# A change to a kernel

A Trainium2 kernel in raw Bass. Each change is traced through the code before it is run; then its result is given, and at the end why.

## The inputs

From the reference program:

~~~python
D_MODEL = 1024
BATCH = 1
SEQ = 256
DEPTH = 2
N_MEM = 256
N_MIXERS = 2
D_MIX = D_MODEL
XA_HEADS = 4
XA_HEAD_DIM = D_MODEL // 16
D_XA = XA_HEADS * XA_HEAD_DIM
D_TOK = D_MIX - D_XA
CONV_WIDTH = 3
ML_HEADS = 4
ML_HEAD_DIM = D_TOK // ML_HEADS
ML_CHUNK = 64
QK_CONV_WIDTH = 4
D_FF = 256 * int(math.ceil(8 * D_MODEL / 3 / 256))
LN_EPS = 1e-5
DEEPNORM_ALPHA = (2.0 * DEPTH) ** 0.25
DEEPNORM_BETA = (8.0 * DEPTH) ** -0.25
N_CONV_LAYERS = (DEPTH + 1) // 2
N_MLSTM_LAYERS = DEPTH // 2
D_IN_CONV = 3 * D_TOK + D_XA
D_IN_MLSTM = 4 * D_TOK + 2 * ML_HEADS + D_XA
DEPTH_2 = 1
CHUNK = 64
MAX_STREAM_CHUNKS = 64
POOL_WINDOWS = (2, 4, 8, 16)
POOL_GROUPS = len(POOL_WINDOWS)
D_POOL = D_MODEL // 2
POOL_GW = D_POOL // POOL_GROUPS
D_CONV = D_MODEL // 2
CONV_WIDTH_2 = 31
N_HEADS = 8
QK_NOPE = 64
QK_ROPE = 32
V_HEAD = 64
Q_LORA = 384
KV_LORA = 256
ROPE_THETA = 10000.0
Q_BLOCK = 128
N_BRANCH = 3
OFF_CONV = D_POOL
OFF_Q = OFF_CONV + 2 * D_CONV
N_EXPERTS = 16
def setup_inputs(seed=0):
    out = dict(first_inputs(seed))
    for name, value in second_inputs(seed + 1).items():
        if name != "x":
            out[name + "_2"] = value
    return out
def setup_inputs(seed=0):
    import zlib
    import numpy as np
    out = dict(_drawn_inputs(seed))
    spreads = {}
    factors = {'head_norm_g': 4.162,
     'b_gate_2': 2.727,
     'conv_b_2': 3.393,
     'conv_ln_g_2': 3.398,
     'conv_ln_b_2': 8.0,
     'q_norm_g_2': 8.0,
     'kv_norm_g_2': 4.369,
     'ln2_b_2': 2.796,
     'pool_scale_2': 5.841}
    for name, (base, spread) in spreads.items():
        noise = np.random.default_rng([zlib.crc32(name.encode()), seed]).standard_normal(out[name].shape)
        drawn = base * np.exp(spread * noise) if base else spread * noise
        out[name] = jnp.asarray(drawn.astype(out[name].dtype))
    for name, factor in factors.items():
        out[name] = (out[name] * factor).astype(out[name].dtype)
    return out
~~~

## The kernel

This version passes the check below. Parts that the changes do not touch are left out, as marked.

~~~python
import collections
import math
from contextlib import ExitStack
import numpy as np
import concourse.bass as bass
from concourse import mybir
from concourse.alu_op_type import AluOpType as ALU
D = 1024
T = 256
FF = 2816
NEXP = 16
NG = 4
# ... lines 13 to 22 left out
    def ffn(gate, up, down, gi, ui, di, chunks, up0, late=None):
# ... lines 24 to 33 left out
    def rows(name, idx, blocks, n0, n1, step=2):
# ... lines 35 to 103 left out
POFF = {}
# ... lines 105 to 112 left out
AR = 10500
class Signal:
    def __init__(self, sem, step=1):
        self.sem, self.step, self.value, self.after, self.dry = sem, step, 0, {}, True
    def up(self, *events):
        self.value += self.step
        for event in events:
            self.after[event] = self.value
        return self.sem, self.step
    def at(self, *event):
        return self.sem, self.after.get(event, self.step) if self.dry else self.after[event]
# ... lines 124 to 126 left out
        self.after[event] = self.value
# ... lines 128 to 133 left out
    def wait_ge(self, sem, value):
        if self.met.get(id(sem), 0) < value:
            self.e.wait_ge(sem, value)
            self.met[id(sem)] = value
# ... lines 138 to 171 left out
def blocks(ap, n):
    return ap.rearrange("p (b n) -> p b n", n=n)
def flat3(z):
    return z.rearrange("p b n -> p (b n)")
def part_cuts(t):
    kb = t[3] - t[2]
    return [0, kb // 2, kb] if tile_width(t) > 512 and kb > 1 else [0, kb]
class Arena:
    def __init__(self, ar, at=0):
        self.ar, self.at = ar, at
    def take(self, n):
        self.at += n
        assert self.at <= AR, self.at
        return self.ar[:, self.at - n:self.at]
def program(nc, A, out):
    f32, f32r, i32 = mybir.dt.float32, mybir.dt.float32r, mybir.dt.int32
    ACT = mybir.ActivationFunctionType
    X = mybir.AxisListType.X
    ctx = ExitStack()
    with ctx:
        def sb(name, shape, dt=f32):
            return ctx.enter_context(nc.sbuf_tensor(name, shape, dt))
        def sem(name):
            return ctx.enter_context(nc.semaphore(name))
        raw = [sb(f"raw{i}", [128, TILE]) for i in range(NR)]
        whi = [sb(f"whi{i}", [128, TILE], f32r) for i in range(NS)]
# ... lines 198 to 205 stand in the diff
        hhi = sb("hhi", [128, 2, 2, T], f32r)
        hlo = sb("hlo", [128, 2, 2, T], f32r)
        gb = sb("gb", [128, 2, D])
        par = sb("par", [128, NPAR])
        brow = sb("brow", [128, 24])
        kT = sb("kT", [128, 2, 2, T])
        vm = sb("vm", [128, 2, 2, T])
        rsum = sb("rsum", [128, 2, 2])
        nmu = sb("nmu", [128, 2])
        dev = sb("dev", [128, 2])
        ve = sb("ve", [128, 2])
        rstd = sb("rstd", [128, 2])
        mhalf = sb("mhalf", [128, 8])
        posi = sb("posi", [128, 2], i32)
        cs = sb("cs", [128, 2, 2, 16])
        gsel = sb("gsel", [128, 2, T], f32r)
        tsel = sb("tsel", [128, 2, T], f32r)
        ar = sb("ar", [128, AR])
        bank_t = [ctx.enter_context(nc.psum_tensor(f"psw{i}", [128, 512], f32)) for i in range(4)]
        bank_t += [ctx.enter_context(nc.psum_tensor(f"psy{i}", [128, 512], f32)) for i in range(4)]
        def P(name, a=0, b=None):
            lo, hi = POFF[name]
            return par[:, lo + a:(hi if b is None else lo + b)]
# ... lines 229 to 247 left out
        expert0 = next(i for i, t in enumerate(tiles) if t[0] == "exp_w_up_2")
        offs = offs[:-1] + offs[expert0:-1]
        tiles = tiles + tiles[expert0:]
        more0 = next(i for i, t in enumerate(tiles) if t[0] == "w_router_2") + 5
        slot, prior = [], []
        for i in range(len(tiles)):
            slot.append(i % NR if i < more0 else NR + i - more0 if i < more0 + 2 else slot[i - NR - 2])
            prior.append(i - NR if NR <= i < more0 else None if i < more0 + 2 else i - NR - 2)
        place = {}
        def emptied(key):
            for s in (act, dve, act2, dve2):
# ... lines 259 to 264 stand in the diff
        cw = first.take(2 * 16 * 4).rearrange("p (s t n) -> p s t n", s=4, t=2)
        posf = first.take(2)
        cosA = cs[:, 0, :, :]
        sinA = cs[:, 1, :, :]
        raw_t = [raw[i][:, :] for i in range(NR)]
        class Memory:
            def __init__(self, arena, qT, pbuf):
                self.qT, self.pbuf = qT, pbuf.rearrange("p (h t n) -> p h t n", h=4, t=2)
                self.pT = [arena.take(2 * T).rearrange("p (m n) -> p m n", m=2) for _ in range(2)]
                self.mx, self.sm, self.ri = arena.take(8), arena.take(8), arena.take(8)
        ob_m = r[:, :, 768:1024]
        arena = Arena(ar)
        qT0 = arena.take(2 * T).rearrange("p (b n) -> p b n", b=2)
        cb = arena.take(2 * T)
        cz = [arena.take(2 * 258).rearrange("p (b n) -> p b n", b=2) for _ in range(2)]
        cacc = [arena.take(2 * T).rearrange("p (b n) -> p b n", b=2) for _ in range(2)]
        m0 = Memory(arena, qT0, arena.take(8 * T))
        cwt = P("conv_w").rearrange("p (b w) -> p b w", w=3)
        arena = Arena(ar)
        qT1 = arena.take(2 * T).rearrange("p (b n) -> p b n", b=2)
        hn = arena.take(768)
        sel = arena.take(512)[0:4].rearrange("p (h n) -> p h n", h=4)
        gs = arena.take(5 * T).rearrange("p (s n) -> p s n", s=5)[0:4]
# ... lines 288 to 293 left out
        qk = [[arena.take(2 * T).rearrange("p (b n) -> p b n", b=2)[0:96] for _ in range(2)], [hf[0:96, s, :, :] for s in range(2)]]
# ... lines 295 to 304 left out
        gin = ar[:, 0:2 * D]
        arena = Arena(ar)
        va_s = ar[:, 0:1024].rearrange("p (t h n) -> p t h n", t=2, h=8)
# ... lines 308 to 310 left out
        hfl = hf[:, :, :, :].rearrange("p a b n -> p (a b n)")
# ... lines 312 to 315 left out
        up_wsum = ar[:, arena.at - 4 * 272:arena.at + 4 * 272]
# ... lines 317 to 323 left out
        more = arena.take(2 * T)
        qf = arena.take(2 * 768).rearrange("p (t h n) -> p t h n", t=2, h=8)
        kf = r[:, :, 0:768].rearrange("p t (h n) -> p t h n", h=8)
        mg = arena.take(8 * T)
        mgb = mg.rearrange("p (b n) -> p b n", b=8)
        G0 = [mg[:, 512 * j:512 * j + 512] for j in range(4)]
        G1 = [flat3(z[:, s, :, :]) for z in (vm, hf) for s in range(2)]
        G2 = [gb[:, s, 512 * h:512 * h + 512] for s in range(2) for h in range(2)]
        gate_t = (G0, G1, G2)
        qkT = [r[0:96, :, 768:1024], blocks(up_wsum[0:96, 1536:2048], 256)]
# ... lines 334 to 341 left out
        pp = blocks(ar[:, 0:2 * D], D)
        arena = Arena(ar, 2 * D)
        pbc = arena.take(NG * T).rearrange("p (e n) -> p e n", e=NG)
# ... lines 345 to 351 left out
        affT = arena.take(T)[0:16]
# ... lines 353 to 357 left out
        s_of = blocks(flat3(hhi[:, 0, :, :]), 128)[0:NG]
# ... lines 359 to 364 left out
        y_hi, y_lo = [flat3(z[:, 1, :, :]) for z in (hhi, hlo)]
        tok_hi, tok_lo = [z[:, :, :].rearrange("p b n -> p (b n)").rearrange("p (t d) -> p t d", t=2) for z in (mhi, mlo)]
        hT_first = [blocks(flat3(z[:, 0, :, :]), 128) for z in (hhi, hlo)]
        hT_last = [z[:, 0:4, 0:128] for z in (xhi, xlo)]
        y_last = [flat3(z[:, 0, :, :]) for z in (hhi, hlo)]
# ... lines 370 to 378 left out
        def tile_views(i):
            t = tiles[i]
            w, n = tile_width(t), t[5] - t[4]
            return blocks(whi[i % NS][:, 0:w], n), blocks(wlo[i % NS][:, 0:w], n)
# ... lines 383 to 389 left out
        def tensor(e):
# ... lines 391 to 393 left out
            def mm(o, l, rr, start, stop):
                return e.matmul(o, l, rr, start=start, stop=stop)
            def tr(o, i, n):
                return e.transpose(o, i, ident[0:n, 0:n])
            class Tile:
                def __init__(self, name, n0=None, made=wlo_made):
                    self.i = i = st["tile"]
                    t = tiles[i]
                    assert t[0] == name and (n0 is None or t[4] == n0), (t, name, n0)
                    st["tile"] += 1
                    self.kb, self.k0, self.n, self.made, self.cuts = t[3] - t[2], t[2], t[5] - t[4], made, part_cuts(t)
                    self.hi, self.lo = tile_views(i)
                def wait(self, k):
                    need.wait_ge(*self.made.at(self.i, sum(k >= c for c in self.cuts[1:])))
                def used(self):
                    return ("tile", self.i)
            def claim(b, *key):
                if b in holder:
                    need.wait_ge(*emptied(holder[b]))
                holder[b] = key
                place[key] = bank_t[b]
                return bank_t[b]
            def bank(*key):
                st["bank"] += 1
                return claim((st["bank"] - 1) % 4, *key)
            def x_rows(n, t=None):
                def wait(k):
                    for t_ in range(2) if t is None else [t]:
                        need.wait_ge(*dve.at("xT", n, k // 4, t_))
                return wait
            def cols(o, w, c0, m, hi, lo, wait):
                for k in range(w.kb):
                    w.wait(k)
                    wait(k)
                    wh, wl = w.hi[:, k, c0:c0 + m], w.lo[:, k, c0:c0 + m]
                    mm(o, wh, hi[:, k, :], k == 0, False)
                    mm(o, wh, lo[:, k, :], False, False)
                    ins = mm(o, wl, hi[:, k, :], False, k == w.kb - 1)
                return ins
            def pair(key, w, hi, lo, wait, m=128):
                b = bank(*key)
# ... lines 435 to 440 stand in the diff
                        w.wait(k)
                        wait(k0 + k)
                        lh, ll = hi[:, k0 + k, 128 * t:128 * t + 128], lo[:, k0 + k, 128 * t:128 * t + 128]
                        st_, en = start and k == 0, stop and k == w.kb - 1
                        for o, c0, c1 in outs:
                            mm(o, lh, w.hi[:, k, c0:c1], st_, False)
                        for o, c0, c1 in outs:
                            mm(o, lh, w.lo[:, k, c0:c1], False, False)
                        for o, c0, c1 in outs:
                            ins = mm(o, ll, w.hi[:, k, c0:c1], False, en)
                    if i < len(done):
                        ins.then_inc(*pe.up(*done[i]))
            def big_rows(tag, name, ntile, hi, lo, wait, splits=((0, 512), (512, 1024)), n0=None, hook={}, tail=False, opened=None):
# ... lines 454 to 456 left out
                for group in row_groups(ntile, tail, opened):
                    begun = opened and group[0] == 0
                    ws = opened["w"] if begun else [Tile(name, n0) for _ in group]
                    for t in range(1 if begun else 0, 2):
                        for j, w in zip(group, ws):
                            stop = j == ntile - 1
                            done = [[("y", tag, t, i)] for i in range(2)] if stop else [[]]
                            done[-1] += [w.used()] if t else []
                            rows_of(w, t, hi, lo, w.k0, outs[t], j == 0, stop, lambda k, j=j: wait(j, k), done if stop or t else ())
# ... lines 466 to 468 left out
            def open_take():
                return [Tile("ffn_w_gate"), Tile("ffn_w_up")]
            def open_half(f, ws, t, wait):
                b = bank("open", f, t)
                for i, w in enumerate(ws):
                    done = ([("bank", ("open", f, t))] if i else []) + ([w.used()] if t else [])
                    rows_of(w, t, xhi, xlo, 0, [(b[:, 256 * i:256 * i + 256], 0, 256)], True, True, wait, [done] if done else ())
            def open_turn(f):
                b = bank("openT", f)
                for t in range(2):
                    need.wait_ge(*dve.at("openh", f, t))
                for ff in range(2):
                    for t in range(2):
                        ins = tr(b[:, 256 * ff + 128 * t:256 * ff + 128 * t + 128], hf[:, 0, t, 128 * ff:128 * ff + 128], 128)
                ins.then_inc(*pe.up(("bank", ("openT", f))))
            def ffn(f, n, opened=None):
                pend, y = [], []
                wait_x = x_rows(n)
                def outs(t):
                    return [(y[2 * t + i][:, :], 512 * i, 512 * i + 512) for i in range(2)]
                def down(w, t, c, done=()):
                    s = c % 2
                    rows_of(w, t, hhi[:, s, :, :], hlo[:, s, :, :], 0, outs(t), c == 0, c == CHUNKS - 1,
                            lambda k: need.wait_ge(*dve.at("hlo", f, c)), done)
                for c in range(CHUNKS):
# ... lines 494 to 504 stand in the diff
                        down(w, 0, d)
                        down(w, 1, d, [[("down", f, d), w.used()]])
                    pend.append(c)
                ws = [Tile("ffn_w_down"), Tile("ffn_w_down")]
                for t in range(2):
                    down(ws[0], t, pend[0], [[ws[0].used()]] if t else ())
                    down(ws[1], t, pend[1], [[("y", ("ffn", f), t, 0)], [("y", ("ffn", f), t, 1)] + ([ws[1].used()] if t else [])])
            def turned(n, t):
                for q in range(2):
                    b = bank("turn", n, t, q)
                    need.wait_ge(*dve.at("x", n, t, q))
                    for k in range(4):
                        kb = 4 * q + k
                        ins = tr(b[:, 128 * k:128 * k + 128], x[:, t, 128 * kb:128 * kb + 128], 128)
# ... lines 519 to 521 left out
            def memory_keys(l):
                pair(("keys", l), Tile("w_kv_mem", 0), mhi, mlo, mem_ready(l))
            def memory_values(l):
                w, b = Tile("w_kv_mem", 256), bank("values", l)
                for t in range(2):
                    rows_of(w, t, mhi, mlo, 0, [(b[:, 256 * t:256 * t + 256], 0, 256)], True, True, mem_ready(l),
                            [[("bank", ("values", l)), w.used()]] if t else ())
            def score(l, h):
# ... lines 530 to 534 left out
                for t in range(2):
                    ins = mm(b[:, 256 * t:256 * t + 256], qT[s:s + 64, blk, 128 * t:128 * t + 128], kT[s:s + 64, l, blk, :], True, True)
# ... lines 537 to 544 left out
            def value(l, h):
# ... lines 546 to 548 left out
                for t in range(2):
                    for m in range(2):
                        c = 256 * t + 64 * h
                        ins = mm(o[:, c:c + 64], p2[:, m, 128 * t:128 * t + 128], vm[:, l, m, 64 * h:64 * h + 64], m == 0, m == 1)
# ... lines 553 to 562 left out
            def conv_mixer():
                pair(("q", 0), Tile("w_in_conv", 2304), xhi, xlo, x_rows(1))
# ... lines 565 to 567 left out
                for j in range(3):
                    for i, part in enumerate((1, 2, 0)):
                        pair(("conv", part, j), Tile("w_in_conv", 768 * part + 256 * j), xhi, xlo, x_rows(1))
                        steps.pop(0)()
            def mlstm_mixer():
                w, b = Tile("w_in_mlstm", 3072), bank("gates")
                for i in range(2):
                    ins = cols(b[0:4, 256 * i:256 * i + 256], w, 4 * i, 4, xhi, xlo, x_rows(4))
                ins.then_inc(*pe.up(("bank", ("gates",)), w.used()))
                pair(("q", 1), Tile("w_in_mlstm", 3080), xhi, xlo, x_rows(4))
# ... lines 578 to 585 left out
                def weights(h):
# ... lines 587 to 589 left out
                    mm(b[:, 0:256], sel[:, h, :], g_AA, True, True).then_inc(*pe.up(("bank", ("decay", h))))
                def attend(h):
# ... lines 592 to 595 left out
                    for f in range(2):
                        mm(b[:, 0:256], k_[:, f, 0:128], q_[:, f, :], f == 0, f == 1)
                    for f in range(2):
                        ins = mm(b[:, 256:384], k_[:, f, 128:256], q_[:, f, 128:256], f == 0, f == 1)
                    ins.then_inc(*pe.up(("bank", ("attend", h))))
                def states(h):
# ... lines 602 to 606 left out
                    mm(b[:, 0:193], s_[:, 0:128], va_l[:, 0, h, 0:193], True, True)
                    mm(b[:, 256:449], s_[:, 128:256], va_l[:, 0, h, 0:193], True, False)
                    ins = mm(b[:, 256:449], s_[:, 256:384], va_l[:, 1, h, 0:193], False, True)
                    ins.then_inc(*pe.up(("bank", ("states", h))))
                splits = ((0, 384), (384, 768))
                big_rows("v", "w_in_mlstm", 4, xhi, xlo, lambda j, k: x_rows(4)(k), splits, 1536,
# ... lines 613 to 616 left out
                for h in range(4):
                    for part in range(2):
                        pair(("head", h, part), Tile("w_in_mlstm", 768 * part + 192 * h), xhi, xlo, x_rows(4), m=96)
                        steps.pop(0)()
                big_rows("o", "w_in_mlstm", 4, xhi, xlo, lambda j, k: x_rows(4)(k), splits, 2304,
# ... lines 622 to 681 left out
            for i, wdt in ((0, 512), (1, 256)):
                w = Tile("w_uq_2", 512 * i)
                for t in range(2):
                    rows_of(w, t, mhi[:, 4:7, :], mlo[:, 4:7, :], 0, [(y[2 * t + i][:, 0:wdt], 0, wdt)], True, True,
                            lambda k: need.wait_ge(*dve.at("latT", 1, 1)), [[("uq", i), w.used()]] if t else ())
            y = [bank("y", "ukv", j) for j in range(4)]
            w = Tile("w_ukv_2")
            for t in range(2):
                rows_of(w, t, hhi[:, 0, :, :], hlo[:, 0, :, :], 0, [(y[2 * t + i][:, :], 512 * i, 512 * i + 512) for i in range(2)], True, True,
                        lambda k: need.wait_ge(*dve.at("latT", 1, 1)), [[("y", "ukv", t, 0)], [("y", "ukv", t, 1)] + ([w.used()] if t else [])])
            gate = {"n": 0}
            def gate_half():
# ... lines 694 to 699 left out
                ins.then_inc(*pe.up(("bank", ("gate", n, j, f)), *([w.used()] if f else [])))
            def project(name, hi, lo, wait, banks):
                for j in range(2):
                    w = Tile(name, 512 * j)
                    for f in range(4):
                        blk = 4 * j + f
                        ins = cols(banks[blk // 2][:, 256 * (blk % 2):256 * (blk % 2) + 256], w, 128 * f, 128, hi, lo, wait)
                    ins.then_inc(*pe.up(("projected", name, j), w.used()))
# ... lines 708 to 740 left out
            def values(h):
# ... lines 742 to 749 left out
                mm(o[1][:, 64 * h:64 * h + 64], p[:, 256:384], va_s[:, 1, h, :], False, True).then_inc(*pe.up(("values", h)))
# ... lines 751 to 779 left out
            mm(b[:, 0:256], ones, dg, True, True).then_inc(*pe.up(("bank", ("rstd",))))
# ... lines 781 to 789 left out
            for t in range(2):
                for n in range(2):
                    b = bank("ple", t, n)
                    rows_of(w, t, hhi[:, 0, :, :], hlo[:, 0, :, :], 0, [(b[:, :], 512 * n, 512 * n + 512)], True, True,
                            lambda k: need.wait_ge(*dve.at("pT")), [[("bank", ("ple", t, n))] + ([w.used()] if t and n else [])])
            turned(7, 1)
            w, b = Tile("w_router_2", 0), bank("router")
            cols(b[0:16, 0:256], w, 0, 16, xhi, xlo, x_rows(7)).then_inc(*pe.up(("bank", ("router",)), w.used()))
# ... lines 798 to 803 left out
            def placing():
# ... lines 805 to 807 left out
                mm(b[:, 0:4], earlier, gk[:, 0, :], True, True)
                mm(b[:, 4:8], earlier, gk[:, 1, :], True, False)
                mm(b[:, 4:8], allone, gk[:, 0, :], False, True)
                mm(b[:, 8:12], allone, gk[:, 0, :], True, False)
                mm(b[:, 8:12], allone, gk[:, 1, :], False, True).then_inc(*pe.up(("bank", ("places",))))
            def spread():
# ... lines 814 to 818 left out
                for e2 in range(NG // 2):
# ... lines 820 to 822 left out
                    for q in range(2):
                        ins = mm(b[:, 256 * q:256 * q + 256], s_of[:, 2 * e2 + q, :], posT, True, True)
                    ins.then_inc(*pe.up(("bank", ("spread", e2))))
            big_rows("pleg", "ple_gate_2", 4, xhi, xlo, lambda j, k: x_rows(7)(k), hook={0: route, 2: placing, 3: spread})
            def experts(v, s):
                def part(p, q, z, src):
# ... lines 829 to 832 left out
                    for k in range(2):
                        c = 128 * (2 * q + k)
                        for t in range(2):
                            ins = mm(b[:, 256 * k:256 * k + 256], src[:, t, c:c + 128], gsel[:, t, :], t == 0, t == 1)
                    ins.then_inc(*s.pe.up(("bank", ("gather", v, p, q, z)), ("picked", p)))
                def weights(p):
# ... lines 839 to 841 left out
                    for i in range(2):
                        c = 8 * p + 4 * i
                        for t in range(2):
                            ins = mm(b[:, 4 * i:4 * i + 4], gsel[:, t, 128 * i:128 * i + 128].bitcast(f32), wgt[:, t, c:c + 4], t == 0, t == 1)
# ... lines 846 to 849 left out
                def up(ex):
                    bg, bu = bank("egate", v, ex), bank("eup", v, ex)
                    c0 = 128 * (ex // 4 % 2)
                    for j in range(4):
                        w = Tile("exp_w_up_2", made=s.wlo_made)
                        for k in range(w.kb):
                            kk = w.k0 + k
                            w.wait(k)
                            for z in range(2):
                                need.wait_ge(*s.act.at("gx", ex // 8, 2 * (kk // 4) + 1, z))
                            lh, ll = xhi[:, kk, c0:c0 + 128], xlo[:, kk, c0:c0 + 128]
                            for b, c in ((bg, 0), (bu, 512)):
                                mm(b[:, :], lh, w.hi[:, k, c:c + 512], kk == 0, False)
                            for b, c in ((bg, 0), (bu, 512)):
                                mm(b[:, :], lh, w.lo[:, k, c:c + 512], False, False)
                            for b, c in ((bg, 0), (bu, 512)):
                                ins = mm(b[:, :], ll, w.hi[:, k, c:c + 512], False, kk == 7)
                        ins.then_inc(*s.pe.up(w.used(), *([("up", ex)] if j == 3 else [])))
                def turn_h(ex):
                    hs = flat3(hf[:, ex % 2, :, :])
                    b = bank("hT", v, ex)
                    need.wait_ge(*s.dve.at("h", ex))
                    for k in range(4):
                        ins = tr(b[:, 128 * k:128 * k + 128], hs[:, 128 * k:128 * k + 128], 128)
                    ins.then_inc(*s.pe.up(("bank", ("hT", v, ex))))
                def down(ex, n):
                    c, key = ex // 4, ("ey", v, ex // 4, n)
                    y = claim(4 + 2 * (c % 2) + n, *key) if ex % 4 == 0 else place[key]
                    w = Tile("exp_w_down_2", 512 * n, made=s.wlo_made)
                    hT_hi, hT_lo = hT_of(ex)
                    need.wait_ge(*s.dve.at("hT", ex))
                    for k in range(4):
                        w.wait(k)
                        mm(y[:, :], hT_hi[:, k, :], w.hi[:, k, :], ex % 4 == 0 and k == 0, False)
                        mm(y[:, :], hT_hi[:, k, :], w.lo[:, k, :], False, False)
                        ins = mm(y[:, :], hT_lo[:, k, :], w.hi[:, k, :], False, ex % 4 == 3 and k == 3)
                    ins.then_inc(*s.pe.up(("edown", ex, n), w.used()))
                def scatter(c, n):
                    yh, yl = y_of(c, n)
                    need.wait_ge(*s.dve.at("T", c))
                    need.wait_ge(*s.dve.at("ysplit", c, n))
                    for t in range(2):
                        b = claim(4 + (2 * t + n if c == NG - 1 else 2 * ((c + 1 + n) % 2) + t), "back", v, c, n, t)
                        mm(b[:, :], tsel[:, c % 2, 128 * t:128 * t + 128], yh, True, False)
                        ins = mm(b[:, :], tsel[:, c % 2, 128 * t:128 * t + 128], yl, False, True)
# ... lines 895 to 897 left out
                for ex in range(NEXP + 1):
# ... lines 899 to 906 left out
                    if ex:
                        down(ex - 1, 0)
# ... lines 909 to 912 left out
                    if ex:
                        down(ex - 1, 1)
# ... lines 915 to 931 left out
        def scalar(e):
            need = Need(e)
            def took(key):
                return ("empty", key)
            def copy(o, i, **k):
                return e.activation(o, i, ACT.Copy, **k)
            def round_tile(i):
# ... lines 939 to 942 left out
                for n in range(len(part_cuts(t)) - 1):
                    c0, c1 = part_cols(i, n)
                    need.wait_ge(*(half_in if i == 0 and n else raw_in[slot[i]]).at("raw", i))
                    copy(whi[i % NS][:, c0:c1], raw_t[slot[i]][:, c0:c1]).then_inc(*made.up((i, n)))
            w = Stream(round_tile, main_tiles)
            def from_bank(key, o, i, *events, **k):
                need.wait_ge(*pe.at("bank", key))
                copy(o, i(place[key]), **k).then_inc(*act.up(took(key), *events))
            def flat(b):
                return b[:, :]
            def open_silu(f):
                for t in range(2):
                    need.wait_ge(*pe.at("bank", ("open", f, t)))
# ... lines 956 to 962 stand in the diff
                    if opened and c == 0:
                        open_silu(f)
                        continue
# ... lines 966 to 983 stand in the diff
                for q in qs:
                    need.wait_ge(*pe.at("bank", ("turn", n, t, q)))
                    copy(xhi[:, 4 * q:4 * q + 4, 128 * t:128 * t + 128],
                         blocks(place["turn", n, t, q][:, :], 128)).then_inc(*act.up(("xhi", n, q, t)))
            def square(n, t):
                need.wait_ge(*act.now())
                need.wait_ge(*dve.at("nmu", n, t))
                e.activation(hfl, r[:, t, :], ACT.Square, bias=nmu[:, t:t + 1],
                             accum_out=dev[:, t:t + 1]).then_inc(*act.up(("sq", n, t)))
            def mem_round(l):
                need.wait_ge(*mem_in.at("memT", l))
                for q in range(4):
                    copy(mhi[:, 2 * q:2 * q + 2, :], memT[:, 2 * q:2 * q + 2, :]).then_inc(*act.up(("memhi", l, q)))
# ... lines 997 to 1016 left out
            def finish(l):
                need.wait_ge(*pe.at("bank", ("mixedT", l)))
                copy(mhi[:, 6:8, :], blocks(place["mixedT", l][:, :], 256)).then_inc(*act.up(("mixhi", l, 0)))
            def conv_mixer():
# ... lines 1021 to 1023 left out
                for j in range(3):
# ... lines 1025 to 1034 left out
                    copy(mhi[:, 2 * j:2 * j + 2, :], cacc[j % 2]).then_inc(*act.up(("mixhi", 0, 1 + j)))
            def mlstm_mixer():
# ... lines 1037 to 1052 left out
                def head(h, part):
# ... lines 1054 to 1058 left out
                    copy(zp[part][:, :, 3:259], blocks(b[0:96, :], 256)).then_inc(*act.up(("zp", h, part)))
                    if h > 1:
                        need.wait_ge(*pe.at("bank", ("attend", h - 2)))
                    for f in range(2):
                        blk = 8 * part + 2 * h + f
                        ins = copy(q_[:, f, :], b[0:96, 256 * f:256 * f + 256], scale=qwt[0:96, blk, 3:4])
                        ins.then_inc(*act.up(("tap3", h, part, f), *([took(("head", h, part))] if f else [])))
                def head_silu(h, part):
                    q_ = qk[h % 2][part]
                    need.wait_ge(*dve.at("taps", h, part))
                    e.activation(q_, q_, ACT.Silu).then_inc(*act.up(("qk", h, part)))
                def states(h):
                    b = place["states", h]
                    need.wait_ge(*dve.at("den", h))
                    for t in range(2):
                        copy(hb[:, t, h, :], b[:, 256 * t:256 * t + 192],
                             scale=den[:, 1, h, t:t + 1]).then_inc(*act.up(("hb", h, t), *([took(("states", h))] if t else [])))
                w.rows(4, {0: decays, 1: lambda: (score(1, 0), score(1, 1)), 2: lambda: score(1, 2), 3: lambda: score(1, 3)})
                for t in range(2):
                    need.wait_ge(*pe.at("y", "v", t, 1))
                    for i in range(2):
                        copy(va_l[:, t, 2 * i:2 * i + 2, 0:192],
                             blocks(place["y", "v", 2 * t + i][:, 0:384], 192)).then_inc(*act.up(took(("y", "v", 2 * t + i)), ("va",)))
# ... lines 1082 to 1096 left out
            def mlstm_turned():
                for q in range(3):
                    need.wait_ge(*pe.at("bank", ("headT", q)))
                    copy(mhi[:, 2 * q:2 * q + 2, :], blocks(place["headT", q][:, :], 256)).then_inc(*act.up(("mixhi", 1, 1 + q)))
# ... lines 1101 to 1111 left out
            copy(xhi[:, 0:4, :], xTr[:, 0:4, :]).then_inc(*act.up(("xhi", 0, 0, 0), ("xhi", 0, 0, 1)))
            w.upto(0)
            need.wait_ge(*xT2_in.at("xT"))
            copy(xhi[:, 4:8, :], xTr[:, 4:8, :]).then_inc(*act.up(("xhi", 0, 1, 0), ("xhi", 0, 1, 1)))
# ... lines 1116 to 1176 left out
            for i, wdt in ((0, 512), (1, 256)):
                w.tile()
                need.wait_ge(*pe.at("uq", i))
                for t in range(2):
                    o = qf[:, t, :, :].rearrange("p h n -> p (h n)")[:, 512 * i:512 * i + wdt]
                    copy(o, place["y", "uq", 2 * t + i][:, 0:wdt]).then_inc(*act.up(("qf", i, t), took(("y", "uq", 2 * t + i))))
            w.rows(1)
            for t in range(2):
                need.wait_ge(*pe.at("y", "ukv", t, 1))
                for i in range(2):
                    yv = place["y", "ukv", 2 * t + i][:, :].rearrange("p (h n) -> p h n", h=4)
                    copy(kf[:, t, 4 * i:4 * i + 4, 0:64], yv[:, :, 0:64])
                    copy(va_s[:, t, 4 * i:4 * i + 4, :], yv[:, :, 64:128]).then_inc(*act.up(("kf", t), took(("y", "ukv", 2 * t + i))))
            gate = {"n": 0}
            def gate_half():
# ... lines 1192 to 1196 left out
                need.wait_ge(*pe.at("bank", ("gate", n, j, f)))
                e.activation(gate_t[n][j][:, 256 * f:256 * f + 256], place["gate", n, j, f][:, 0:256], ACT.Identity if n else ACT.Sigmoid,
                             bias=P("b_gate", blk, blk + 1)).then_inc(*act.up(("gate", n, j), took(("gate", n, j, f))))
            def gate_sigmoid(n, j):
                o = gate_t[n][j]
                need.wait_ge(*act.at("gate", n, j))
# ... lines 1203 to 1205 left out
            for g in range(4):
                need.wait_ge(*pe.at("bank", ("poolw", g)))
                copy(mhi[:, g, :], place["poolw", g][:, 0:256], scale=P("pool_scale", g, g + 1)).then_inc(*act.up(("poolhi", g)))
# ... lines 1209 to 1236 left out
            for q in range(2):
                need.wait_ge(*pe.at("bank", ("headsT", q)))
                copy(mhi[:, 2 * q:2 * q + 2, :], blocks(place["headsT", q][:, :], 256)).then_inc(*act.up(("headshi", q)))
            gate_half()
            need.wait_ge(*dve.at("normed"))
            for k in range(4):
                e.activation(ca[:, k, :], ca[:, k, :], ACT.Silu, bias=P("conv_lb", k, k + 1),
# ... lines 1244 to 1248 left out
            copy(mhi[:, 4:8, :], ca).then_inc(*act.up(("convhi",)))
# ... lines 1250 to 1253 left out
            for i in range(2):
                w.tile()
                for j in (2 * i, 2 * i + 1):
                    need.wait_ge(*dve.at("sum", j))
                    copy(mhi[:, 2 * j:2 * j + 2, :], mgb[:, 2 * j:2 * j + 2, :]).then_inc(*act.up(("mergedhi", j)))
            need.wait_ge(*p_in.at("pT"))
            copy(hhi[:, 0, :, :], pTr).then_inc(*act.up(("pThi",)))
# ... lines 1261 to 1272 left out
            for t in range(2):
                need.wait_ge(*dve.at("x", 7, t, 1))
                copy((mhi, mlo)[0][:, :, :].rearrange("p b n -> p (b n)")[:, D * t:D * t + D], x[:, t, :]).then_inc(*act.up(("tokhi", t)))
            need.wait_ge(*pool.at("sel4"))
            copy(s_of, sel4).then_inc(*act.up(("s_of",)))
# ... lines 1278 to 1286 left out
            def experts(v, s):
                def gather(p):
                    def part(q, z, dst):
# ... lines 1290 to 1292 left out
                        copy(dst[:, 2 * q:2 * q + 2, :],
                             blocks(place["gather", v, p, q, z][:, :], 256)).then_inc(*s.act.up(took(("gather", v, p, q, z)), ("gx", p, q, z)))
                    return [lambda: None] + [lambda q=q, z=z, dst=dst: part(q, z, dst) for q in range(4) for z, dst in enumerate((xhi, xlo))]
                def up(ex):
                    for _ in range(4):
                        w.tile()
                    need.wait_ge(*s.pe.at("up", ex))
                    if ex > 1:
                        need.wait_ge(*s.dve.at("hT", ex - 2))
                    e.activation(flat3(hf[:, ex % 2, :, :]), place["egate", v, ex][:, :],
                                 ACT.Silu).then_inc(*s.act.up(("silu", ex), took(("egate", v, ex))))
                    w.ahead()
                def turn_h(ex):
# ... lines 1306 to 1310 left out
                    copy(hT_of(ex)[0], blocks(place["hT", v, ex][:, :], 128)).then_inc(*s.act.up(("hThi", ex)))
                def take(c, n):
# ... lines 1313 to 1319 left out
                    copy(y_of(c, n)[0], place["ey", v, c, n][:, :]).then_inc(*s.act.up(("yhi", c, n)))
# ... lines 1321 to 1362 left out
        def vector(e):
            need = Need(e)
            def took(key):
                return ("empty", key)
# ... lines 1367 to 1376 left out
            def rest(lo, src, hi, event, scale=None):
                need.wait_ge(*act.at(*event))
                if scale is None:
                    return e.tensor_tensor(lo, src, hi.bitcast(f32), ALU.subtract)
                return e.scalar_tensor_tensor(out=lo, in0=src, scalar=scale, in1=hi.bitcast(f32), op0=ALU.mult, op1=ALU.subtract)
            def then(ins, *events):
                ins.then_inc(*dve.up(*events))
                need.wait_ge(*dve.now())
            def open_gate(f):
                for t in range(2):
                    need.wait_ge(*act.at("opensilu", f, t))
                    e.tensor_tensor(hf[:, 0, t, :], hf[:, 0, t, :], place["open", f, t][:, 256:512],
# ... lines 1389 to 1395 stand in the diff
                    if opened and c == 0:
                        open_gate(f)
                        continue
# ... lines 1399 to 1416 stand in the diff
                y = place["y", tag, 2 * t + h]
                need.wait_ge(*pe.at("y", tag, t, h))
                alpha = ALPHA1 if n < 6 else ALPHA2
                e.scalar_tensor_tensor(out=half_of(r, t, h), in0=half_of(x, t, h), scalar=2 * alpha if half else alpha, in1=y[:, :],
                                       op0=ALU.mult, op1=ALU.add,
                                       accum_out=rsum[:, t, h:h + 1]).then_inc(*dve.up(("r", n, t, h), took(("y", tag, 2 * t + h))))
            def mean(n, t):
                need.wait_ge(*dve.at("r", n, t, 1))
                e.tensor_scalar(nmu[:, t:t + 1], rsum[:, t, 0:1], rsum[:, t, 1:2], -1.0 / D, ALU.add,
                                ALU.mult).then_inc(*dve.up(("nmu", n, t)))
            def sums(n, t, tag, half):
# ... lines 1428 to 1447 left out
            def turned(n, t, qs=(0, 1)):
                for q in qs:
                    rest(xlo[:, 4 * q:4 * q + 4, 128 * t:128 * t + 128], blocks(place["turn", n, t, q][:, :], 128),
                         xhi[:, 4 * q:4 * q + 4, 128 * t:128 * t + 128],
                         ("xhi", n, q, t)).then_inc(*dve.up(("xT", n, q, t), took(("turn", n, t, q))))
# ... lines 1453 to 1478 left out
            def mem_rest(l):
                for q in range(4):
                    rest(mlo[:, 2 * q:2 * q + 2, :], memT[:, 2 * q:2 * q + 2, :], mhi[:, 2 * q:2 * q + 2, :],
# ... lines 1482 to 1503 left out
            def score(l, h):
# ... lines 1505 to 1507 left out
                then(e.tensor_reduce(m2, blocks(place["score", l, h][:, :], 256), X, ALU.max, negate=True))
# ... lines 1509 to 1519 left out
            def finish(l):
                rest(mlo[:, 6:8, :], blocks(place["mixedT", l][:, :], 256), mhi[:, 6:8, :],
                     ("mixhi", l, 0)).then_inc(*dve.up(("mix", l, 0), took(("mixedT", l))))
            def conv_mixer():
# ... lines 1524 to 1526 left out
                for j in range(3):
# ... lines 1528 to 1533 left out
                    then(e.tensor_tensor(cz[q][:, :, 2:258], blocks(cb, 256), blocks(place["conv", 2, j][:, :], 256), ALU.mult),
# ... lines 1535 to 1550 left out
                    e.tensor_tensor(cacc[q], cacc[q], blocks(place["conv", 0, j][:, :], 256),
                                    ALU.mult).then_inc(*dve.up(("gated", j), took(("conv", 0, j))))
                    steps.pop(0)()
                    rest(mlo[:, 2 * j:2 * j + 2, :], cacc[q], mhi[:, 2 * j:2 * j + 2, :],
                         ("mixhi", 0, 1 + j)).then_inc(*dve.up(("mix", 0, 1 + j)))
            def mlstm_mixer():
# ... lines 1557 to 1572 left out
                def decay_columns():
                    need.wait_ge(*pe.at("bank", ("decays",)))
                    e.tensor_copy(ac, blocks(place["decays",][:, 0:16], 8)).then_inc(*dve.up(took(("decays",))))
# ... lines 1576 to 1630 left out
            for q in range(2):
                rest(xlo[:, 4 * q:4 * q + 4, :], xTr[:, 4 * q:4 * q + 4, :], xhi[:, 4 * q:4 * q + 4, :],
                     ("xhi", 0, q, 0)).then_inc(*dve.up(("xT", 0, q, 0), ("xT", 0, q, 1)))
# ... lines 1634 to 1696 left out
            for i, nb, g in ((0, 3, "q_g"), (1, 2, "kv_g")):
                for k in range(nb):
                    hi, lo = (mhi[:, 4 + k, :], mlo[:, 4 + k, :]) if i == 0 else (hhi[:, 0, k, :], hlo[:, 0, k, :])
# ... lines 1700 to 1728 left out
            gate = {"n": 0}
# ... lines 1730 to 1743 left out
            for i in range(2):
                w.tile()
                for j in (2 * i, 2 * i + 1):
                    need.wait_ge(*pe.at("projected", "pool_proj_2", i))
                    need.wait_ge(*act.at("gate", 0, j))
# ... lines 1749 to 1794 left out
            rest(mlo[:, 4:8, :], ca, mhi[:, 4:8, :], ("convhi",)).then_inc(*dve.up(("convT",)))
# ... lines 1796 to 1811 left out
            rest(hlo[:, 0, :, :], pTr, hhi[:, 0, :, :], ("pThi",)).then_inc(*dve.up(("pT",)))
# ... lines 1813 to 1865 left out
            def experts(v, s):
# ... lines 1867 to 1886 left out
                def up(ex):
                    for _ in range(4):
                        w.tile()
                    hs = flat3(hf[:, ex % 2, :, :])
                    need.wait_ge(*s.act.at("silu", ex))
                    need.wait_ge(*s.dve.at("wsl", ex // 8))
                    e.scalar_tensor_tensor(out=hs, in0=place["eup", v, ex][:, :], scalar=wsl[:, ex:ex + 1], in1=hs, op0=ALU.mult,
                                           op1=ALU.mult).then_inc(*s.dve.up(("h", ex), took(("eup", v, ex))))
                    w.ahead()
                def turn_h(ex):
                    hi, lo = hT_of(ex)
# ... lines 1898 to 1900 left out
                def take(c, n):
                    hi, lo = y_of(c, n)
# ... lines 1903 to 1905 left out
                    if n == 0:
# ... lines 1907 to 1910 left out
                        e.tensor_scalar(tsel[:, c % 2, :], pbc[:, c, :], col[:, 0:1], None, ALU.is_equal).then_inc(*s.dve.up(("T", c)))
# ... lines 1912 to 1981 left out
        def gpsimd(e):
            need = Need(e)
            def then(ins, *events):
                ins.then_inc(*pool.up(*events))
                need.wait_ge(*pool.now())
# ... lines 1987 to 2056 left out
            for g in range(4):
                src, lo = up_[:, g, :], 0
# ... lines 2059 to 2089 left out
            e.dma_start(pTr, blocks(A["pT"][:, :], T)).then_inc(*p_in.up(("pT",)))
# ... lines 2091 to 2131 left out
        def sync(e):
# ... lines 2133 to 2148 left out
            e.dma_start(xTr[:, 0:4, :], blocks(A["xT"][:, :], T)[:, 0:4, :]).then_inc(*xT_in.up(("xT",)))
            load(0, 0, half)
            e.dma_start(xTr[:, 4:8, :], blocks(A["xT"][:, :], T)[:, 4:8, :]).then_inc(*xT2_in.up(("xT",)))
# ... lines 2152 to 2158 left out
            e.dma_start(memT, blocks(A["memT"][:, :], T)).then_inc(*mem_in.up(("memT", 0)))
            for i in range(NR, main_tiles):
                if i == again:
# ... lines 2162 to 2165 left out
                    e.dma_start(memT, blocks(A["memT"][:, :], T)).then_inc(*mem_in.up(("memT", 1)))
# ... lines 2167 to 2215 left out
def lay_out(inputs):
# ... lines 2217 to 2224 left out
    def put(name, v):
        lo, hi = POFF[name]
# ... lines 2227 to 2269 left out
~~~

## The check

Each version is built for the chip and then run in the instruction-level simulator with its race detector on. The run must end, and the outputs must be finite and agree with the reference within bounds. A version can fail by a data race, a semaphore race, a deadlock, NaN or inf, wrong values, a read of memory that it has not written, or a refusal by the build. The simulator fills memory that was never written with NaN and refuses most reads of bytes that still belong to an earlier tile.

## Change 1, to the kernel above

~~~diff
--- before.py
+++ after.py
@@ -198,8 +198,8 @@
         wlo = [sb(f"wlo{i}", [128, TILE], f32r) for i in range(NS)]
         x = sb("x", [128, 2, D])
         r = sb("r", [128, 2, D])
-        xhi = sb("xhi", [128, 8, T], f32r)
-        xlo = sb("xlo", [128, 8, T], f32r)
+        xs = sb("xs", [128, 2, 8, T], f32r)
+        xhi, xlo = xs[:, 0, :, :], xs[:, 1, :, :]
         mhi = sb("mhi", [128, 8, T], f32r)
         mlo = sb("mlo", [128, 8, T], f32r)
         hf = sb("hf", [128, 2, 2, T])
@@ -259,6 +259,7 @@
                 if s.knows("empty", key):
                     return s.at("empty", key)
             return act.at("empty", key)
+        corr = [ar[:, AR - 512 + 256 * j:AR - 256 + 256 * j] for j in range(2)]
         first = Arena(ar)
         memT = blocks(first.take(8 * T), T)
         xTr = blocks(first.take(8 * T), T)
@@ -435,6 +436,19 @@
                 for j in range(w.n // m):
                     ins = cols(b[0:m, 256 * j:256 * j + 256], w, m * j, m, hi, lo, wait)
                 ins.then_inc(*pe.up(("bank", key), w.used()))
+            def parted(key, w, wait):
+                for j in range(2):
+                    b = bank(*key, j)
+                    for k in range(w.kb):
+                        w.wait(k)
+                        wait(k)
+                        wh, wl = w.hi[:, k, 128 * j:128 * j + 128], w.lo[:, k, 128 * j:128 * j + 128]
+                        if k:
+                            mm(b[:, 256:512], wl, xhi[:, k, :], False, False)
+                        ins = mm(b[:, :], wh, xs[:, :, k, :], k == 0, k == w.kb - 1)
+                        if k == 0:
+                            mm(b[:, 256:512], wl, xhi[:, k, :], False, False)
+                    ins.then_inc(*pe.up(("bank", (*key, j)), *([w.used()] if j else [])))
             def rows_of(w, t, hi, lo, k0, mine, start, stop, wait, done=()):
                 for i, outs in enumerate([[o] for o in mine] if stop else [mine]):
                     for k in range(w.kb):
@@ -494,11 +508,11 @@
                     if opened and c == 0:
                         open_half(f, opened, 1, wait_x)
                         continue
-                    pair(("gate", f, c), Tile("ffn_w_gate"), xhi, xlo, wait_x)
+                    parted(("gate", f, c), Tile("ffn_w_gate"), wait_x)
                     if opened and c == 1:
                         open_turn(f)
                         pend.append(0)
-                    pair(("up", f, c), Tile("ffn_w_up"), xhi, xlo, wait_x)
+                    parted(("up", f, c), Tile("ffn_w_up"), wait_x)
                     if 0 < c < CHUNKS - 1:
                         w, d = Tile("ffn_w_down"), pend.pop(0)
                         y = y or [claim(4 + j, "y", ("ffn", f), j) for j in range(4)]
@@ -956,7 +970,7 @@
                     e.activation(hf[:, 0, t, :], place["open", f, t][:, 0:256], ACT.Silu).then_inc(*act.up(("opensilu", f, t)))
             def open_turn(f):
                 need.wait_ge(*pe.at("bank", ("openT", f)))
-                copy(hhi[:, 0, :, :], blocks(place["openT", f][:, :], 256)).then_inc(*act.up(("hhi", f, 0)))
+                copy(hhi[:, 0, :, :], blocks(place["openT", f][:, :], 256)).then_inc(*act.up(("hhi", f, 0, 0)))
             def ffn(f, opened=False, between={}):
                 for c in range(CHUNKS):
                     s = c % 2
@@ -966,18 +980,25 @@
                     w.tile()
                     if opened and c == 1:
                         open_turn(f)
+                    for j in range(2):
+                        need.wait_ge(*pe.at("bank", ("gate", f, c, j)))
+                        copy(hf[:, s, j, :], place["gate", f, c, j][:, 256:512]).then_inc(*act.up(("gcorr", f, c, j)))
                     w.tile()
-                    hs = hf[:, s, :, :].rearrange("p b n -> p (b n)")
-                    need.wait_ge(*pe.at("bank", ("gate", f, c)))
-                    e.activation(hs, place["gate", f, c][:, :], ACT.Silu).then_inc(*act.up(("silu", f, c), took(("gate", f, c))))
+                    for j in range(2):
+                        need.wait_ge(*dve.at("gate", f, c, j))
+                        e.activation(hf[:, s, j, :], hf[:, s, j, :], ACT.Silu).then_inc(*act.up(("silu", f, c, j)))
+                    for j in range(2):
+                        need.wait_ge(*pe.at("bank", ("up", f, c, j)))
+                        copy(corr[j], place["up", f, c, j][:, 256:512]).then_inc(*act.up(("ucorr", f, c, j)))
                     if c in between:
                         between[c]()
                     if 0 < c < CHUNKS - 1:
                         w.tile()
-                    need.wait_ge(*dve.at("h", f, c))
-                    if c > 1:
-                        need.wait_ge(*pe.at("down", f, c - 2))
-                    copy(hhi[:, s, :, :].rearrange("p b n -> p (b n)"), hs).then_inc(*act.up(("hhi", f, c)))
+                    for j in range(2):
+                        need.wait_ge(*dve.at("h", f, c, j))
+                        if c > 1:
+                            need.wait_ge(*pe.at("down", f, c - 2))
+                        copy(hhi[:, s, j, :], hf[:, s, j, :]).then_inc(*act.up(("hhi", f, c, j)))
                 w.tile()
                 w.tile(1)
             def turned(n, t, qs=(0, 1)):
@@ -1389,7 +1410,7 @@
                                     ALU.mult).then_inc(*dve.up(("openh", f, t), took(("open", f, t))))
             def open_turn(f):
                 rest(hlo[:, 0, :, :], blocks(place["openT", f][:, :], 256), hhi[:, 0, :, :],
-                     ("hhi", f, 0)).then_inc(*dve.up(("hlo", f, 0), took(("openT", f))))
+                     ("hhi", f, 0, 0)).then_inc(*dve.up(("hlo", f, 0), took(("openT", f))))
             def ffn(f, opened=False, between={}):
                 for c in range(CHUNKS):
                     s = c % 2
@@ -1399,18 +1420,24 @@
                     w.tile()
                     if opened and c == 1:
                         open_turn(f)
+                    for j in range(2):
+                        need.wait_ge(*act.at("gcorr", f, c, j))
+                        e.tensor_tensor(hf[:, s, j, :], hf[:, s, j, :], place["gate", f, c, j][:, 0:256],
+                                        ALU.add).then_inc(*dve.up(("gate", f, c, j), took(("gate", f, c, j))))
                     w.tile()
-                    hs = hf[:, s, :, :].rearrange("p b n -> p (b n)")
-                    hh, hl = [q[:, s, :, :].rearrange("p b n -> p (b n)") for q in (hhi, hlo)]
-                    need.wait_ge(*act.at("silu", f, c))
-                    need.wait_ge(*pe.at("bank", ("up", f, c)))
-                    e.tensor_tensor(hs, hs, place["up", f, c][:, :], ALU.mult).then_inc(*dve.up(("h", f, c), took(("up", f, c))))
+                    for j in range(2):
+                        need.wait_ge(*act.at("ucorr", f, c, j))
+                        then(e.tensor_tensor(corr[j], corr[j], place["up", f, c, j][:, 0:256], ALU.add), took(("up", f, c, j)))
+                        need.wait_ge(*act.at("silu", f, c, j))
+                        e.tensor_tensor(hf[:, s, j, :], hf[:, s, j, :], corr[j], ALU.mult).then_inc(*dve.up(("h", f, c, j)))
                     if c in between:
                         between[c]()
                     if 0 < c < CHUNKS - 1:
                         w.tile()
-                    need.wait_ge(*dve.at("h", f, c))
-                    rest(hl, hs, hh, ("hhi", f, c)).then_inc(*dve.up(("hlo", f, c)))
+                    for j in range(2):
+                        need.wait_ge(*dve.at("h", f, c, j))
+                        rest(hlo[:, s, j, :], hf[:, s, j, :], hhi[:, s, j, :],
+                             ("hhi", f, c, j)).then_inc(*dve.up(("hlo", f, c), ("hlo", f, c, j)))
                 w.tile()
                 w.tile(1)
             def add(n, t, h, tag, half):
~~~

### Trace

1. The hunks in order.
   - `xs` [128,2,8,T] replaces the two tensors `xhi` and `xlo`, which become views of it. Bytes are unchanged.
   - `corr` names two 256-column pieces at the top of `ar`: 9988–10243 and 10244–10499.
   - `parted` is new in tensor. It uses two banks per tile, moving operand `xs[:, :, k, :]`, and events `("bank", (*key, j))`.
   - `ffn` in tensor calls `parted` for gate and up.
   - In scalar, `open_turn` renames its event to `("hhi", f, 0, 0)`. The body adds copies `gcorr` and `ucorr` and splits silu and hhi by j.
   - In vector, `open_turn` waits on the renamed event. The body adds `+` for gate and up, and splits the product and the residual by j.

2. Arithmetic of `parted`. The tile has n=256, so j=0,1 take weight columns 0–127 and 128–255. For k=0, `ins = mm(b[:, :], wh, xs[:, :, k, :], k == 0, ...)` starts the whole 512-column bank: columns 0–255 get wh·xhi, columns 256–511 get wh·xlo. Then wl·xhi is added to 256–511 with start False. For k=1..7, wl·xhi comes first, then the full product. The last, k=7, full product has stop True and covers both halves. Columns 0–255 end as Σwh·xhi, and 256–511 as Σ(wh·xlo + wl·xhi). Their sum has the same three products that `cols` gave.

3. Are the `has_written` bits right? The Trainium skill's PSUM page says the starting matmul clears the bits of the bank for the quadrants it writes, then sets its own columns. The only start writes all 512 columns and 128 partitions, before any wl matmul. No second start occurs in the bank, so no partial sum is dropped.

4. Is the moving operand legal? Its free shape is 2×256 with a step of 2048 elements between blocks, inside one partition's row of 4096. Output is 512 fp32 columns, one bank, and the moving limit is 512. The partition dimension remains dim 0. The output is 2-D and the operand 3-D with equal counts; whether the builder compares shapes is not settled by printed lines. Small risk remains.

5. View use. `xhi[:, k, :]`, `z[:, 0:4, 0:128]` and `xhi[:, 4 * q:4 * q + 4, ...]` all index a three-dimensional access pattern, which a view supplies. Dtype stays f32r, so `.bitcast(f32)` on slices still holds.

6. Bank rotation, opened case. The last open half takes bank b+1; chunk 1 gate takes b+2, b+3; openT takes b; up j=0 takes b+1; up j=1 takes b+2, held by `("gate", f, 1, 0)`. Is that one emptied without needing up? Vector runs `open_turn` (needs openT, already issued on PE), then waits `gcorr` and adds with `took(("gate", f, c, j))`. Scalar runs `open_turn`, then gcorr. No step needs up, so there is no cycle. Chunk 2 gates take b+3 and b, freed by gate (1,1) and by the openT residual.

7. Middle chunk: gate 2 and up 2 fill all four banks. Gate c+1 claims gate c's banks, freed by vector adds. Up c+1 claims up c's, freed by `then(..., took(("up", f, c, j)))`, which needs ucorr, silu c and gate c. All precede it. The last chunk omits the down tile in the loop but has the same bank order.

8. Does freeing on vector alone cover scalar's read of the bank? Vector's add waits `act.at("gcorr", f, c, j)` or ucorr, whose increments sit on the copies themselves. Hence PE's wait on vector follows both reads. Scalar and vector never touch one bank together: while vector adds j=0, scalar reads j=1, a different bank.

9. Tile stream. Scalar's gcorr now stands between the gate and up `w.tile()`. It needs PE's gate, hence the gate tile's whi and wlo, both produced by the first `w.tile()` on each queue or before. The up tile's own `w.tile()` comes after that. PE gate does not need it. `Stream` is left out, so its look-ahead cannot be read, but the calls keep their number and order.

10. `hf` reuse. gcorr at chunk c writes `hf[:, s, j, :]`, last read by vector's residual at c-2. PE's down(c-2), issued in chunk c-1, waits `("hlo", f, c-2)`, and gate c follows on PE. gcorr waits gate c, so it is ordered. For chunk 2 after an opened chunk 0, PE's transposes of `hf[:, 0]` precede gate 2. Chain inside a chunk: copy → `gcorr` → add → `("gate",...)` → silu → `("silu",...)` → product → `("h",...)`. Each crossing is waited.

11. `corr` reuse. ucorr at chunk c overwrites what the product of c-1 read. The bank release fires on the add, before the product, so it does not suffice. Scalar's hhi loop in c-1 waits `dve.at("h", f, c, j)` for j=0 and 1, placed on the products. That closes it. Add to product on vector: `then` waits `dve.now()`, as the Vector page demands for a same-engine read after write.

12. `hhi`/`hlo`. Scalar waits `pe.at("down", f, c - 2)` before each copy, and vector's residual waits `("hhi", f, c, j)`. `("hlo", f, c)` is recorded twice; `up` keeps the later value, so PE's down waits for j=1 as well, which follows j=0 on vector. `("va",)` already relies on this recording. PE reading hhi is covered because each residual waits its hhi copy.

13. Does `corr` overlap live data? memT and xTr end at 4096, cw and posf at 4226, and the conv mixer's arena at 512+512+1032+1024+2048+1024+24 = 6176. All lie below 9988. The mLSTM arena's later takes and the gpsimd fills are left out; an early fill of columns above 9988 cannot be excluded, though no printed line makes one.

14. New operands: vector adds take one PSUM and one SBUF input, which is legal. Scalar copies PSUM to fp32 SBUF. Printed waits on the removed names `("silu", f, c)`, `("h", f, c)` and `("hhi", f, c)` are all replaced.

15. Weighing: no fault follows from the printed lines. The riskiest new access is scalar's overwrite of `corr[j]`, closed by `need.wait_ge(*dve.at("h", f, c, j))` of the chunk before. What remains is the unseen top of `ar`, with a data race as its likely form, and the shape rule for the wide matmul. The forecast is a pass.

Verdict before the run: it passes the check (chance of passing: 80 in 100).

### Result

The version deadlocked.

~~~text
DeadlockException: Deadlock detected!
simulate(): machine quiescent with 21 timeline(s) still parked — deadlock:
  core 0 I-3432: parked on SemWait { wait: SyncWait { sync_type: semaphore, id: 101, ant_name: Some("s_act"), wait_mode: sem_ge_imm, wait_value: Some(3), wait_reg: None }, receive_overhead_ns: 7 }
  core 0 I-71: parked on SemWait { wait: SyncWait { sync_type: semaphore, id: 105, ant_name: Some("s_wlo"), wait_mode: sem_ge_imm, wait_value: Some(8), wait_reg: None }, receive_overhead_ns: 0 }
  core 0 I-7486: parked on SemWait { wait: SyncWait { sync_type: semaphore, id: 102, ant_name: Some("s_dve"), wait_mode: sem_ge_imm, wait_value: Some(109), wait_reg: None }, receive_overhead_ns: 35 }
  core 0 I-7792: parked on SemWait { wait: SyncWait { sync_type: semaphore, id: 101, ant_name: Some("s_act"), wait_mode: sem_ge_imm, wait_value: Some(496), wait_reg: None }, receive_overhead_ns: 12 }
  core 0 I-919: parked on SemWait { wait: SyncWait { sync_type: semaphore, id: 100, ant_name: Some("s_pe"), wait_mode: sem_ge_imm, wait_value: Some(375), wait_reg: None }, receive_overhead_ns: 8 }
[cut]
~~~

## Trying a fix

Scalar's likely parked wait is `s_pe` at 375, and vector's is `s_act` at 3. Scalar's first two printed increments are the `xhi` copies, so 3 would be the first `gcorr`. The change lengthened the ffn key from `("gate", f, c)` to `("gate", f, c, j)` through `parted(("gate", f, c), ...)`. The later gate projections already record `("bank", ("gate", n, j, f))`, so the two families share keys such as `("gate", 0, 0, 0)`. `up` keeps the last value, so the first `gcorr` waits for an increment made far later in the program. PE needs earlier gate results to get there, which closes the circle. `place` and the `empty` records, where `emptied` asks `act` first, are shared too. A repair must separate the names. The ffn side is fully printed, while the projection's claim is left out. No printed key meets `("up", f, c, j)`.

~~~diff
--- before.py
+++ after.py
@@ -509,5 +509,5 @@
                         open_half(f, opened, 1, wait_x)
                         continue
-                    parted(("gate", f, c), Tile("ffn_w_gate"), wait_x)
+                    parted(("ffngate", f, c), Tile("ffn_w_gate"), wait_x)
                     if opened and c == 1:
                         open_turn(f)
@@ -982,6 +982,6 @@
                         open_turn(f)
                     for j in range(2):
-                        need.wait_ge(*pe.at("bank", ("gate", f, c, j)))
-                        copy(hf[:, s, j, :], place["gate", f, c, j][:, 256:512]).then_inc(*act.up(("gcorr", f, c, j)))
+                        need.wait_ge(*pe.at("bank", ("ffngate", f, c, j)))
+                        copy(hf[:, s, j, :], place["ffngate", f, c, j][:, 256:512]).then_inc(*act.up(("gcorr", f, c, j)))
                     w.tile()
                     for j in range(2):
@@ -1423,6 +1423,6 @@
                     for j in range(2):
                         need.wait_ge(*act.at("gcorr", f, c, j))
-                        e.tensor_tensor(hf[:, s, j, :], hf[:, s, j, :], place["gate", f, c, j][:, 0:256],
-                                        ALU.add).then_inc(*dve.up(("gate", f, c, j), took(("gate", f, c, j))))
+                        e.tensor_tensor(hf[:, s, j, :], hf[:, s, j, :], place["ffngate", f, c, j][:, 0:256],
+                                        ALU.add).then_inc(*dve.up(("gate", f, c, j), took(("ffngate", f, c, j))))
                     w.tile()
                     for j in range(2):
~~~

With `ffngate` the bank event, the `place` entry and the `empty` record of each ffn gate bank are its own, so `gcorr` waits for its own product and PE's claims wait for vector's add. No count of increments or bytes changes. The first fault stopped the run at the first chunk, so later ones may be hidden: `corr` at the top of `ar` may meet a left-out fill or load. The wide matmul did build, which removes that doubt. Chance of passing: 82 in 100.

The patched version passed the check.

The run confirms that separating the ffn gate banks' names cures the deadlock, and the outputs agree; the patched version was not run on a chip. The top of `ar` and the wide matmul passed with it. It gives up no part of the change and adds no wait. Vector's own event `("gate", f, c, j)` keeps its name, which meets no printed `dve` record. Reading 375 and 3 as the two `gcorr` waits rests partly on left-out lines.

## Why change 1 failed

The rule is in `Signal`: `self.after[event] = self.value` keeps one count per tuple, and the later record wins. `emptied` adds to it with `for s in (act, dve, act2, dve2)`: where `act` knows the key, the release that vector records is not consulted. `knows` is left out, so that half rests on its name.

Before the change `("gate", f, c)` had three members and could not equal the four-member key. These are real semaphore waits, so a chip would hang too (not run).

The trace in hindsight. No step compared the new keys with names used elsewhere. Step 14 said that waits on the removed names "are all replaced", but never searched for a prior owner of `("gate", f, c, j)`. The printed scalar code holds `place["gate", n, j, f][:, 0:256]` and `took(("gate", n, j, f))`, which would have shown it.

Step 12 even noted that "`up` keeps the later value", yet applied it only to `("hlo", f, c)`.

Steps 6, 7 and 8 are false for the colliding gate banks. They took vector's release as the one that PE awaits, whereas the lookup likely gives scalar's later one. That one still follows scalar's read, but cannot be met in time. Step 9 is false in the same way: for a colliding key `gcorr` needs PE's count at the branch gate, and so later tiles that scalar rounds only after `gcorr`. Step 10 also relied on "gcorr waits gate c" as if it named the FFN's bank event. Step 15's "no fault follows from the printed lines" is false, since the colliding lines are printed.

The suspicions left in step 15, the top of `ar` and the shape of the wide matmul, are not what failed; the patched version keeps both.

To carry over. When a change adds, lengthens or reshapes an event or bank key in a kernel whose key tables span the whole program, compare the new tuple with every other use of its first word, and check which record a repeated key returns.
